# A change to a kernel

A Trainium2 kernel in raw Bass. Each change is traced through the code before it is run; then its result is given, and at the end why.

## The inputs

From the reference program:

~~~python
D_MODEL = 1024
BATCH = 1
SEQ = 256
DEPTH = 2
NSA_HEADS = 8
NSA_KV_GROUPS = 2
NSA_HPG = NSA_HEADS // NSA_KV_GROUPS
NSA_HEAD_DIM = 64
NSA_WIDTH = NSA_HEADS * NSA_HEAD_DIM
NSA_KV_WIDTH = NSA_KV_GROUPS * NSA_HEAD_DIM
NSA_N_KV = 6
CMP_BLOCK = 32
CMP_STRIDE = 16
SEL_BLOCK = 64
SEL_TOP_N = 16
WINDOW = 512
NSA_QBLOCK = 64
POOL_WINDOWS = (2, 4, 8, 16)
POOL_GROUPS = len(POOL_WINDOWS)
POOL_WIDTH = D_MODEL - NSA_WIDTH
POOL_GROUP_DIM = POOL_WIDTH // POOL_GROUPS
A_IN = NSA_WIDTH + NSA_N_KV * NSA_KV_WIDTH + 3 * NSA_HEADS + POOL_WIDTH
GLA_HEADS = 4
GLA_KEY_WIDTH = D_MODEL // 2
GLA_VAL_WIDTH = D_MODEL
GLA_DK = GLA_KEY_WIDTH // GLA_HEADS
GLA_DV = GLA_VAL_WIDTH // GLA_HEADS
GLA_GATE_RANK = 16
GLA_TAU = 16.0
GLA_CHUNK = 64
C_IN = 2 * GLA_KEY_WIDTH + 2 * GLA_VAL_WIDTH + GLA_GATE_RANK
D_FF = 4 * D_MODEL
N_EVEN = (DEPTH + 1) // 2
N_ODD = DEPTH // 2
ALPHA = (2 * DEPTH) ** 0.25
BETA = (8 * DEPTH) ** -0.25
LN_EPS = 1e-5
MASK_VALUE = -1e30
DEPTH_2 = 1
def setup_inputs(seed=0):
    out = dict(first_inputs(seed))
    for name, value in second_inputs(seed + 1).items():
        if name != "x":
            out[name + "_2"] = value
    return out
def setup_inputs(seed=0):
    import zlib
    import numpy as np
    out = dict(_drawn_inputs(seed))
    spreads = {}
    factors = {'a_cmp_pos': 8.0,
     'a_cmp_b1': 21.903,
     'c_gate_b': 5.487,
     'dn_norm_g_2': 2.846,
     'sgu_ln_g_2': 6.026,
     'sgu_ln_b_2': 37.303,
     'spatial_b_2': 2.9,
     'router_group_b_2': 6.204,
     'router_expert_b_2': 32.968,
     'ln2_b_2': 2.858}
    for name, (base, spread) in spreads.items():
        noise = np.random.default_rng([zlib.crc32(name.encode()), seed]).standard_normal(out[name].shape)
        drawn = base * np.exp(spread * noise) if base else spread * noise
        out[name] = __import__('jax').numpy.asarray(drawn.astype(out[name].dtype))
    for name, factor in factors.items():
        out[name] = (out[name] * factor).astype(out[name].dtype)
    return out
~~~

## The kernel

This version passes the check below. Parts that the changes do not touch are left out, as marked.

~~~python
from contextlib import ExitStack
import concourse.bass as bass
from concourse import mybir
ALU = mybir.AluOpType
ACT = mybir.ActivationFunctionType
AX = mybir.AxisListType
F32 = mybir.dt.float32
BF16 = mybir.dt.bfloat16
F32R = mybir.dt.float32r
P = 128
T = 256
TT = T // P
D = 1024
KT = D // P
BANK = 512
# ... lines 16 to 24 left out
NORM_EPS = 1e-6
NEG = -1e30
NCMP = (T - 32) // 16 + 1
# ... lines 28 to 33 stand in the diff
        return ap.broadcast_to(shape)
    with ExitStack() as ctx:
        def sb(name, shape, dt=F32):
            return ctx.enter_context(nc.sbuf_tensor(name, shape, dt))
        sems = {}
        def S(name):
            if name not in sems:
                sems[name] = ctx.enter_context(nc.semaphore(name))
            return sems[name]
        PS = ctx.enter_context(nc.psum_tensor("PS", [P, 8, BANK], F32))
# ... lines 44 to 46 left out
        xt = sb("xt", [P, TT, D])
        x_hi = sb("x_hi", [P, KT, T], F32R)
        x_lo = sb("x_lo", [P, KT, T], F32R)
        o_hi = sb("o_hi", [P, KT, T], F32R)
        o_lo = sb("o_lo", [P, KT, T], F32R)
        res = sb("res", [P, TT, D])
        gb = sb("gb", [P, 2, D])
        ident = sb("ident", [P, P])
        identb = sb("identb", [P, P], BF16)
        maskb = sb("maskb", [P, P], BF16)
        ones = sb("ones", [P, P])
        tri = sb("tri", [P, P])
        tril = sb("tril", [P, P])
        blk = sb("blk", [P, P])
        lvl = sb("lvl", [P, LEVELS, P], BF16)
        lvl0 = sb("lvl0", [P, P])
        cmk = sb("cmk", [P, TT, 16])
        cma = sb("cma", [P, TT, 16])
        hmask = sb("hmask", [P, 4])
        vec = sb("vec", [P, P])
        cw = sb("cw", [P, P])
# ... lines 68 to 75 left out
        st = sb("st", [P, 96])
        AR = sb("AR", [P, 15500])
        cst = sb("cst", [P, 4])
        def carve(off, *dims, p=P):
            n = 1
            for d in dims:
                n *= d
            v = AR[0:p, off:off + n]
            if len(dims) == 1:
                return v
            names = "abcd"[:len(dims)]
            kw = {names[i]: dims[i] for i in range(len(dims) - 1)}
            return v.rearrange(f"p ({' '.join(names)}) -> p {' '.join(names)}", **kw)
# ... lines 89 to 113 left out
        a_rc = carve(9056, 4, T)
# ... lines 115 to 127 left out
        c_la, c_t1 = carve(5120, TT, 512), carve(6144, TT, 512)
# ... lines 129 to 131 left out
        c_rs = carve(8192, 4, T)
# ... lines 133 to 136 left out
        s_q, s_k, s_v = carve(0, 4, T), carve(1024, 4, T), carve(2048, 4, T)
        s_o = s_q
        s_z = res[:].rearrange("p t (k n) -> p (t k) n", n=T)
        DB = 3072
        s_D, s_DT, s_qd, s_B, s_Ti, s_R, s_Y, s_Kb, s_Kd, s_Vb, s_Bl = (carve(DB + i * 1024, TT, 4, P) for i in range(11))
        s_A, s_QK, s_U, s_WT = s_D, s_DT, s_Y, s_Bl
        s_S = carve(DB + 11 * 1024, 2, 4, P)
# ... lines 144 to 150 stand in the diff
        u_u, u_v = carve(4096, TT, D), carve(6144, TT, D)
        u_wT, u_w = carve(8192, 8, P), carve(9216, 8, P)
        s_vn = sb("s_vn", [P, 4, P])
# ... lines 154 to 156 left out
        e_cb = carve(0, NEXP, T)
        e_cT = carve(4096, T, p=NEXP)
# ... lines 159 to 164 left out
        def cols(pre, src, c0, n, first=0):
# ... lines 166 to 168 left out
        def rowsof(pre, src, r0, n, first=0):
# ... lines 170 to 183 left out
        def mlp_stream(l):
            w1, w2 = A["mlp_w1"][l], A["mlp_w2"][l]
# ... lines 186 to 200 left out
        for hb in range(2):
# ... lines 202 to 234 left out
        use, used = {}, [0] * 8
        cmp_used = []
        reached = [0]
        pieces_for = {}
        def claim(pe, name, bank):
            n = used[bank]
            used[bank] += 1
            use[name] = bank, n
            if n:
                pe.wait_ge(S(f"evac{bank}"), n)
            return PS[:, bank, :]
        def close(ins, name, chunk=None):
            bank, n = use[name]
            ins.then_inc(S(f"full{bank}"), 1)
            pieces_for[name] = reached[0]
            if chunk is not None:
                release[chunk] = f"full{bank}", n + 1
# ... lines 252 to 255 left out
        def evacuated(ins, name):
            ins.then_inc(S(f"evac{use[name][0]}"), 1)
        def read_out(eng, name):
            bank, n = use[name]
            eng.wait_ge(S(f"evac{bank}"), n + 1)
        turn = [0]
        def nxt(lo=0, hi=8):
            turn[0] += 1
            return lo + turn[0] % (hi - lo)
        block = ctx.enter_context(nc.Block())
        @block.tensor
        def _(pe):
            passed = [0]
            mm = nc.tensor.matmul
            def spent(ins, chunk):
                passed[0] += 1
                ins.then_inc(S("w_spent"), 1)
                release[chunk] = "w_spent", passed[0]
            def take(chunk):
                m = part[chunk]
                reached[0] = m + 1
                pe.wait_ge(S("pieces_split"), m + 1)
                return m % PARTS
            def products(out, a_hi, a_lo, b_hi, b_lo, first, last):
# ... lines 280 to 293 stand in the diff
                wh, wl = colview(w_hi, n), colview(w_lo, n)
                ps = claim(pe, chunk, nxt(lo, hi))
                for t in range(TT):
                    for k in range(KT):
                        c = slice(t * P, (t + 1) * P)
                        ins = products(ps[:, t * W:(t + 1) * W], x_hi[:, k, c], x_lo[:, k, c], wh[:, k, :], wl[:, k, :], k == 0, k == KT - 1)
                close(ins, chunk, chunk)
            def by_rows(chunk, k0, pre, first, last):
                n = take(chunk)
                wh, wl = rowview(w_hi, n), rowview(w_lo, n)
                for t in range(TT):
                    for half in range(2):
                        if first:
                            claim(pe, (pre, t, half), 2 * t + half)
                        for k in range(2):
                            c, b = slice(t * P, (t + 1) * P), slice(half * BANK, (half + 1) * BANK)
# ... lines 310 to 313 left out
                if not last:
                    spent(ins, chunk)
            def with_x(ps, w, t=None):
                for i, x in enumerate((x_hi, x_lo)):
                    for k in range(KT):
                        if t is None:
                            ins = mm(ps, w[:, k, :], x[:, k, :].bitcast(F32), start=i + k == 0, stop=i * k == KT - 1)
                        else:
                            ins = mm(ps, x[:, k, t * P:(t + 1) * P].bitcast(F32), w[:, k, :], start=i + k == 0, stop=i * k == KT - 1)
                return ins
            def transposes(src, pre, lo=0, hi=8):
                for j in range(4):
                    ps = claim(pe, (pre, j), nxt(lo, hi))
                    for k in (2 * j, 2 * j + 1):
                        for t in range(TT):
                            o = (k - 2 * j) * T + t * P
# ... lines 330 to 350 stand in the diff
                wh, wl = colview(w_hi, n), colview(w_lo, n)
                ps = claim(pe, ("ak", i), nxt())
                for k in range(KT):
                    ins = products(ps[:, 0:T], wh[:, k, 0:P], wl[:, k, 0:P], x_hi[:, k, :], x_lo[:, k, :], k == 0, k == KT - 1)
                close(ins, ("ak", i))
                ps = claim(pe, ("av", i), nxt())
                for t in range(TT):
                    for k in range(KT):
                        c = slice(t * P, (t + 1) * P)
                        ins = products(ps[:, t * P:(t + 1) * P], x_hi[:, k, c], x_lo[:, k, c], wh[:, k, P:W], wl[:, k, P:W], k == 0, k == KT - 1)
# ... lines 361 to 458 left out
            pe.wait_ge(S("o_split"), TT + 2)
            for i in range(2, 4):
# ... lines 461 to 481 stand in the diff
                ps = claim(pe, ("gz", t), nxt())
                ins = mm(ps, c_a[:, t * P:(t + 1) * P], gw2, start=True, stop=True)
                close(ins, ("gz", t))
            for i in range(2):
                by_feature(("gk", i))
            for t in range(TT):
                read_out(pe, ("gz", t))
                ps = claim(pe, ("gb", t), nxt())
                for h in range(4):
                    ins = mm(ps[:, h * P:(h + 1) * P], c_la[:, t, h * P:(h + 1) * P], tri[:], start=True, stop=True)
# ... lines 492 to 494 left out
            for i in range(4):
                by_feature(("gr", i))
# ... lines 497 to 533 left out
            for j in range(2):
                read_out(pe, ("go", 2 * j + 1))
                ps = claim(pe, ("gn", j), nxt())
# ... lines 537 to 539 left out
                close(ins, ("gn", j))
            for i in range(4):
                pe.wait_ge(S("o_split"), TT + 2 + i + 1)
# ... lines 543 to 553 stand in the diff
                mm(ps[:, t * 8:t * 8 + 8], tri[:], s_sc[:, 1, t, :], start=True, stop=True)
            for t in range(TT):
# ... lines 556 to 562 stand in the diff
                    pe.wait_ge(S("qk_squares"), 4 * hb + j + 1)
                    ps = claim(pe, ("qn", hb, j), nxt())
                    ins = mm(ps, ones[:], s_sq[:, j % 2].rearrange("p a b -> p (a b)"), start=True, stop=True)
                    close(ins, ("qn", hb, j))
                if hb == 0:
                    by_feature(("z", 0))
# ... lines 569 to 573 left out
                pe.wait_ge(S("qk_normed"), 4 * hb + 4)
                pe.wait_ge(S("qkv_done"), 6 * hb + 6)
                for t in range(TT):
                    for what, rhs in (("kk", s_k), ("kq", s_q)):
# ... lines 578 to 657 left out
                for j in range(2):
                    pe.wait_ge(S("dn_squares"), 2 * hb + j + 1)
# ... lines 660 to 679 left out
            for t in range(TT):
                pe.wait_ge(S("sgu_v"), t + 1)
                for j in range(2):
                    ps = claim(pe, ("sp", t, j), nxt())
                    for g in range(4):
                        ins = mm(ps[:, g * P:(g + 1) * P], u_wT[:, 4 * j + g, :], u_v[:, t, (4 * j + g) * P:(4 * j + g + 1) * P], start=True, stop=True)
                    close(ins, ("sp", t, j))
            for t in range(TT):
                for j in range(2):
                    read_out(pe, ("sp", t, j))
            transposes(u_u, "gT")
            pe.wait_ge(S("o_split"), TT + 2 + 4 + 4 + 4)
            for i in range(4):
                by_feature(("yg", i), o_hi, o_lo)
            for i in range(4):
# ... lines 695 to 705 stand in the diff
                ins = nc.tensor.transpose(ps[0:NEXP, t * P:(t + 1) * P], e_sm[:, 15, t, :], ident[:])
            close(ins, "ct")
            read_out(pe, "ct")
            for j in range(NEXP // 2):
                ps = claim(pe, ("cb", j), nxt(4, 8))
                for e in (2 * j, 2 * j + 1):
# ... lines 712 to 719 stand in the diff
                    by_rows(("ed", e - 1), 2 * ((e - 1) % 4), "m5", e == 1, e == NEXP)
        @block.vector
        def _(ve):
            v = nc.vector
            steps = [0]
            def after(ins):
                steps[0] += 1
                ins.then_inc(S("vec_step"), 1)
                ve.wait_ge(S("vec_step"), steps[0])
            pieces = [0]
            def split_ahead(n):
                while pieces[0] < min(n + PARTS - 1, len(split)):
                    m = pieces[0]
                    pieces[0] += 1
                    ve.wait_ge(S("hi_split"), m + 1)
                    v.tensor_tensor(w_lo[:, m % PARTS], ring[:, index[split[m]] % RING], w_hi[:, m % PARTS].bitcast(F32), ALU.subtract)\
                        .then_inc(S("pieces_split"), 1)
            def bank(name):
                split_ahead(pieces_for[name])
                return full(ve, name)
            def read(name):
                split_ahead(pieces_for[name])
# ... lines 742 to 748 stand in the diff
            def layer_norm(l, alpha):
                for t in range(TT):
                    if l:
                        ve.wait_ge(S("xt_ready"), TT * (l - 1) + t + 1)
                    for n in range(2):
                        ps = bank((f"m{l}", t, n))
                        r = res[:, t, n * BANK:(n + 1) * BANK]
                        evacuated(v.scalar_tensor_tensor(r, xt[:, t, n * BANK:(n + 1) * BANK], alpha, ps, ALU.mult, ALU.add), (f"m{l}", t, n))
                        read((f"m{l}", t, n))
                        ins = v.bn_stats(st[:, 16 * t + 6 * n:16 * t + 6 * n + 6], r)
# ... lines 759 to 772 stand in the diff
                        for k in (2 * j, 2 * j + 1):
                            o = slice((k - 2 * j) * T, (k - 2 * j + 1) * T)
                            ins = v.tensor_scalar(n_v[:, j, o], ps[:, o], col(f"g{l}", k), col(f"b{l}", k), ALU.mult, ALU.add)
                        evacuated(ins, (f"nT{l}", j))
                        read((f"nT{l}", j))
                        after(v.tensor_copy(hi, n_v[:, j]))
                    else:
                        ve.wait_ge(S("x_hi"), 2 * l + j // 2 + 1)
                    v.tensor_tensor(lo, n_v[:, j], hi.bitcast(F32), ALU.subtract).then_inc(S("x_split"), 1)
            v.memset(rows, 0.0).then_inc(S("rows_zero"), 1)
            v.memset(ones[:], 1.0)
            v.memset(cst[:, 0:1], LN_EPS)
            v.memset(cst[:, 1:2], NORM_EPS)
# ... lines 786 to 802 stand in the diff
                    ins = v.tensor_copy(a_k2[64 * par:64 * par + 64, :, g, :], ps[64 * g:64 * g + 64, :, :, par])
            evacuated(ins, ("acmp", 0))
            read(("acmp", 0))
            read("vec")
            for kv in range(2):
                for h in range(2):
                    ins = v.tensor_tensor(a_kb[:, kv, 8 * h:8 * h + 8], a_k2[:, kv, :, 8 * h:8 * h + 120].rearrange("q g (c p) -> q p g c", p=8),
                                          posc[:, kv, 8 * h:8 * h + 8].unsqueeze(2).unsqueeze(3).broadcast_to([P, 8, 2, NCMP]), ALU.add)
# ... lines 811 to 813 left out
            ve.wait_ge(S("consts"), 1)
            evacuated(v.tensor_tensor(a_vc.rearrange("p i g d -> p i (g d)"), ps[:, P:2 * P].unsqueeze(1).broadcast_to([P, 4, P]),
                                      hmask[:].unsqueeze(2).broadcast_to([P, 4, P]), ALU.mult), "ac2")
# ... lines 817 to 827 left out
            ve.wait_ge(S("c_exp"), 1)
# ... lines 829 to 860 left out
            for t in range(TT):
                ve.wait_ge(S("attn_hi"), t + 1)
# ... lines 863 to 866 left out
            v.memset(cst[:, 2:3], 0.0).then_inc(S("o_split"), TT)
# ... lines 868 to 871 left out
            def feed_forward(l, ln):
                features(ln)
                for c in range(NFF):
# ... lines 875 to 877 left out
                    hi, lo = flat(o_hi[:, k:k + 2]), flat(o_lo[:, k:k + 2])
                    after(v.tensor_copy(hi, h))
                    v.tensor_tensor(lo, h, hi.bitcast(F32), ALU.subtract).then_inc(S("hidden"), 1)
# ... lines 881 to 883 left out
            ve.wait_ge(S("x_split"), 12)
# ... lines 885 to 887 left out
            for t in range(TT):
                ps = bank(("gz", t))
                ve.wait_ge(S("softplus"), t + 1)
# ... lines 891 to 900 left out
            ve.wait_ge(S("gla_scaled"), 1)
# ... lines 902 to 921 left out
            for h in range(4):
                if h % 2 == 0:
                    ve.wait_ge(S("gla_rstd"), h // 2 + 1)
# ... lines 925 to 936 left out
            evacuated(v.tensor_copy(s_ab[:], ps[:, 0:32].rearrange("p (t c) -> p t c", t=TT)), "ab")
            read("ab")
            v.tensor_tensor(y_, s_ab[:, :, 0:8], adt[:, 1:2].broadcast_to([P, TT, 8]), ALU.add).then_inc(S("ab_ready"), 1)
            ve.wait_ge(S("ab_act"), 1)
            ve.wait_ge(S("ab_ready"), 1)
# ... lines 942 to 946 left out
            evacuated(v.tensor_copy(s_sc[:, 2:4].rearrange("p a t h -> p (a t h)"), ps[:, 0:32]), "gc")
            read("gc")
            v.tensor_tensor(f_kd, glast, gcum, ALU.subtract).then_inc(S("gate_diff"), 1)
            ve.wait_ge(S("gate_exp"), 1)
            v.tensor_tensor(f_kb, e_g, beta, ALU.mult)
            for hb in range(2):
                hs = slice(4 * hb, 4 * hb + 4)
                if hb:
                    ve.wait_ge(S("o_split"), TT + 2 + 4 + 2)
                v.memset(s_raw[:, :, :, 0:3], 0.0).then_inc(S("raw_pad"), 1)
                for n in range(6):
                    name = ("qkv"[n // 2], 2 * hb + n % 2)
                    read(name)
                    ve.wait_ge(S("raw_pad"), hb + 1)
                    if n >= 2:
                        ve.wait_ge(S("qkv_done"), 6 * hb + n - 1)
                    first = (n // 2) * 8 + 4 * hb + 2 * (n % 2)
                    for tap in range(3, -1, -1):
                        for m in range(2):
                            o, x = s_acc[:, n % 2, m], s_raw[:, n % 2, m, tap:tap + T]
                            wt = cw[:, tap * 24 + first + m:tap * 24 + first + m + 1]
# ... lines 968 to 972 left out
                            after(ins)
                    ins.then_inc(S("convolved"), 1)
# ... lines 975 to 981 stand in the diff
                    return ap[:, t, hs].unsqueeze(2).broadcast_to([P, 4, P])
                for t in range(TT):
                    v.tensor_tensor(s_M[:, 4 * t:4 * t + 4], tri[:].unsqueeze(1).broadcast_to([P, 4, P]), per_head(g_, t), ALU.mult)\
                        .then_inc(S("gate_rows"), 1)
                for t in range(TT):
                    ps = bank(("GB", hb, t))
                    for h in range(4):
                        o, gc = slice(h * P, (h + 1) * P), gcum[:, t, 4 * hb + h:4 * hb + h + 1]
                        v.tensor_scalar(s_DT[:, t, h], ps[:, o], gc, 0.0, ALU.subtract, ALU.min)
                        ins = v.tensor_scalar(s_D[:, t, h], ps[:, o], gc, 0.0, ALU.subtract, ALU.max)
                    ins.then_inc(S("decay_args"), 1)
                    ve.wait_ge(S("decay_rows"), hb * TT + t + 1)
                    after(v.tensor_copy(s_el[:, :, 2 * t:2 * t + 2], s_qd[:, t].rearrange("p h (c x) -> p h c x", x=CH)[:, :, :, CH - 1]))
                    ins = v.tensor_tensor(s_qd[:, t], s_qd[:, t], s_q[:, :, t * P:(t + 1) * P], ALU.mult)
                    ins.then_inc(S("q_decayed"), 1)
                for t in range(TT):
                    ps = bank(("kk", hb, t))
                    ve.wait_ge(S("decay_masked"), hb * TT + t + 1)
# ... lines 1000 to 1011 left out
                for t in range(TT):
# ... lines 1013 to 1019 left out
                    ve.wait_ge(S("inv_start"), hb * TT + t + 1)
# ... lines 1021 to 1052 left out
                for j in range(2):
                    ve.wait_ge(S("dn_rstd"), 2 * hb + j + 1)
                    o = flat(s_on[:, 2 * j:2 * j + 2])
                    after(v.scalar_tensor_tensor(o, flat(s_o[:, 2 * j:2 * j + 2]), col("dn_g"), s_rn[:, j * BANK:(j + 1) * BANK], ALU.mult, ALU.mult))
                    read(("z", 2 * hb + j))
                    after(v.tensor_tensor(o, o, flat(s_z[:, 4 * hb + 2 * j:4 * hb + 2 * j + 2]), ALU.mult))
                    split_operand(o, 4 * hb + 2 * j)
            for i in range(4):
                ps = bank(("yd", i))
                read(("gd", i))
                evacuated(v.tensor_tensor(flat(s_y[:, 2 * i:2 * i + 2]), ps, flat(s_sg[:, 2 * i:2 * i + 2]), ALU.mult), ("yd", i))
            for i in range(4, 8):
                read(("uv", i))
            for t in range(TT):
                for i in range(2):
                    ins = v.bn_stats(st[:, 16 * t + 6 * i:16 * t + 6 * i + 6], u_v[:, t, i * BANK:(i + 1) * BANK])
# ... lines 1069 to 1077 stand in the diff
                for j in range(2):
                    for i in range(2):
                        read(("uv", 2 * j + i))
# ... lines 1081 to 1084 left out
                    evacuated(ins, ("sp", t, j))
            for j in range(4):
                ve.wait_ge(S("gated_hi"), j + 1)
                ps = bank(("gT", j))
                evacuated(v.tensor_tensor(flat(o_lo[:, 2 * j:2 * j + 2]), ps, flat(o_hi[:, 2 * j:2 * j + 2]).bitcast(F32), ALU.subtract), ("gT", j))
            read(("gT", 3))
            v.memset(cst[:, 2:3], 0.0).then_inc(S("o_split"), 4)
# ... lines 1092 to 1104 left out
            evacuated(v.tensor_tensor(e_lg, ps, brt[:].unsqueeze(1).broadcast_to([P, TT, 20]), ALU.add), "rl")
# ... lines 1106 to 1127 left out
            ve.wait_ge(S("router_exp"), 2)
# ... lines 1129 to 1146 left out
            for e in range(NEXP):
# ... lines 1148 to 1150 left out
                evacuated(v.tensor_tensor(e_uc[:, e % 2], ps, e_cb[:, e:e + 1].broadcast_to([P, 2, T]), ALU.mult), ("eu", e))
# ... lines 1152 to 1155 left out
                hi, lo = flat(o_hi[:, k:k + 2]), flat(o_lo[:, k:k + 2])
                after(v.tensor_copy(hi, flat(e_h[:, e % 2])))
                v.tensor_tensor(lo, flat(e_h[:, e % 2]), hi.bitcast(F32), ALU.subtract).then_inc(S("expert_h"), 1)
            layer_norm(5, ALPHA2)
        @block.scalar
        def _(act):
            a = nc.scalar.activation
            steps = [0]
            def after(ins):
                steps[0] += 1
                ins.then_inc(S("act_step"), 1)
                act.wait_ge(S("act_step"), steps[0])
            pieces = [0]
            def split_ahead(n):
                while pieces[0] < min(n + PARTS - 1, len(split)):
                    m = pieces[0]
                    pieces[0] += 1
                    arrived(act, split[m])
                    if m >= PARTS:
                        sem, value = release[split[m - PARTS]]
                        act.wait_ge(S(sem), value)
                    a(w_hi[:, m % PARTS], ring[:, index[split[m]] % RING], ACT.Copy).then_inc(S("hi_split"), 1)
            def bank(name):
                split_ahead(pieces_for[name])
                return full(act, name)
            def read(name):
                split_ahead(pieces_for[name])
                read_out(act, name)
            def copy(name, out, in_=None, scale=1.0, func=ACT.Copy):
                ps = bank(name)
                evacuated(a(out, ps if in_ is None else in_(ps), func, scale=scale), name)
            def flat(ap):
                return ap.rearrange("p a b -> p (a b)")
# ... lines 1189 to 1199 stand in the diff
                    ps = bank((f"nT{l}", j))
                    for k in (2 * j, 2 * j + 1):
                        o = slice((k - 2 * j) * T, (k - 2 * j + 1) * T)
                        ins = a(n_v[:, j, o], ps[:, o], ACT.Identity, scale=col(f"g{l}", k), bias=col(f"b{l}", k))
                    evacuated(ins, (f"nT{l}", j))
                    read((f"nT{l}", j))
                    a(flat(x_hi[:, 2 * j:2 * j + 2]), n_v[:, j], ACT.Copy).then_inc(S("x_hi"), 1)
            act.wait_ge(S("rows_zero"), 1)
            def load(dst, src):
                loads[0] += 1
                act.dma_start(dst, src).then_inc(S("small"), 16)
            loads = [0]
            for i, (name, l) in enumerate(LN_VECS):
# ... lines 1213 to 1234 left out
            for j in range(4):
                ps = bank(("xT", j))
                a(flat(x_hi[:, 2 * j:2 * j + 2]), ps, ACT.Copy).then_inc(S("x0_hi"), 1)
# ... lines 1238 to 1257 left out
            a(a_sc[:, :, :, 0:NCMP], a_sc[:, :, :, 0:NCMP], ACT.Exp).then_inc(S("c_exp"), 1)
# ... lines 1259 to 1281 left out
            for j in range(2):
                ps = bank(("ap", j))
                for g in (2 * j, 2 * j + 1):
                    o = slice((g - 2 * j) * T, (g - 2 * j + 1) * T)
                    ins = a(a_ps[:, j, o], ps[:, o], ACT.Copy, scale=col("pool_scale", g))
                evacuated(ins, ("ap", j))
            deviations(("m0", 1, 1))
            def feed_forward(l, ln):
                features(ln)
                for c in range(NFF):
                    copy((f"f{l}w1", c), f_h[:, c % 4], func=ACT.Relu)
                deviations((f"m{ln + 1}", 1, 1))
            feed_forward(0, 0)
            features(1)
            for j in range(2):
                copy(("gq", j), flat(c_q[:, 2 * j:2 * j + 2]), scale=float(P) ** -0.5)
# ... lines 1298 to 1304 stand in the diff
            for t in range(TT):
                ps = bank(("gb", t))
                a(flat(c_eb[:, t]), ps, ACT.Exp, scale=1.0 / 16)
                evacuated(a(flat(c_en[:, t]), ps, ACT.Exp, scale=-1.0 / 16), ("gb", t))
# ... lines 1309 to 1314 left out
                copy(("gk2", t), flat(c_k2[:, t]))
            for h in range(4):
                ps = bank(("go", h))
# ... lines 1318 to 1338 stand in the diff
            def silu(hb, n):
# ... lines 1340 to 1359 stand in the diff
                act.wait_ge(S("raw_pad"), hb + 1)
                for n in range(6):
                    if n >= 2:
                        silu(hb, n - 2)
                    copy(("qkv"[n // 2], 2 * hb + n % 2), s_raw[:, n % 2, :, 3:3 + T], lambda ps: ps.rearrange("p (a b) -> p a b", a=2))
# ... lines 1365 to 1372 stand in the diff
                for t in range(TT):
                    ps = bank(("GB", hb, t))
                    act.wait_ge(S("decay_args"), hb * TT + t + 1)
                    evacuated(a(flat(s_qd[:, t]), ps, ACT.Exp), ("GB", hb, t))
                    a(flat(s_DT[:, t]), flat(s_DT[:, t]), ACT.Exp).then_inc(S("decay_rows"), 1)
                    a(flat(s_D[:, t]), flat(s_D[:, t]), ACT.Exp, scale=-1.0).then_inc(S("decay_exp"), 1)
# ... lines 1379 to 1387 left out
                    copy(("U", hb, t), flat(s_U[:, t]))
                    copy(("W", hb, t), flat(s_WT[:, t]))
# ... lines 1390 to 1397 stand in the diff
            for i in (4, 5, 6, 7, 0, 1, 2, 3):
                copy(("uv", i), (u_u if i < 4 else u_v)[:, :, (i % 4) * W:(i % 4 + 1) * W], lambda ps: ps.rearrange("p (t n) -> p t n", t=TT), func=ACT.Gelu)
# ... lines 1400 to 1406 left out
            for j in range(4):
                ps = bank(("gT", j))
# ... lines 1409 to 1414 stand in the diff
            for j in range(NEXP // 2):
                copy(("cb", j), flat(e_cb[:, 2 * j:2 * j + 2]))
            for e in range(NEXP):
                if e >= 2:
                    act.wait_ge(S("expert_h"), e - 1)
                copy(("eg", e), flat(e_sg[:, e % 2]), func=ACT.Silu)
            deviations(("m5", 1, 1))
        @block.gpsimd
        def _(pool):
            gp = nc.gpsimd
            steps = [0]
            def after(ins):
                steps[0] += 1
                ins.then_inc(S("pool_step"), 1)
                pool.wait_ge(S("pool_step"), steps[0])
# ... lines 1430 to 1432 left out
            def load_affine(n):
                for i in range(2):
                    gp.dma_start(gb[:, i, :], AFF[n][i].unsqueeze(0).broadcast_to([P, D])).then_inc(S("affine"), 16)
            def keep(ap, pattern, base, mult, fill=0.0):
                after(gp.affine_select(out=ap, in_=ap, compare_op=ALU.is_ge, fill=fill, base=base, pattern=pattern, channel_multiplier=mult))
# ... lines 1438 to 1451 stand in the diff
                keep(grid(ap, CH), [[CH, P // CH], [0, CH]], CH - 1, -1)
            keep(tri[:], [[1, P]], 0, -1)
            keep(tril[:], [[-1, P]], -1, 1)
            for l in range(LEVELS):
                b = 1 << l
                ap = grid(lvl[:, l], 2 * b)
                keep(ap, [[-2 * b, P // 2 // b], [0, 2 * b]], 0, 1)
                keep(ap, [[2 * b, P // 2 // b], [0, 2 * b]], b - 1, -1)
                keep(ap, [[0, P // 2 // b], [1, 2 * b]], -b, 0)
            keep(grid(lvl0[:], 2), [[-2, P // 2], [0, 2]], -1, 1)
            keep(grid(lvl0[:], 2), [[2, P // 2], [0, 2]], 1, -1)
            keep(grid(lvl0[:], 2), [[0, P // 2], [-1, 2]], 0, 0)
            keep(cmk[:], [[P, TT], [-16, 16]], -31, 1)
            keep(hmask[:], [[-32, 4]], 0, 1)
            keep(hmask[:], [[32, 4]], 31, -1)
            gp.tensor_scalar(cma[:], cmk[:], -1.0, -NEG, ALU.add, ALU.mult).then_inc(S("consts"), 1)
# ... lines 1468 to 1470 left out
            ins.then_inc(S("win_counts"), 1)
            pool.wait_ge(S("win_recip"), 1)
# ... lines 1473 to 1484 left out
            gp.tensor_tensor(a_r, a_r, ua[:, :, 16:E], ALU.subtract).then_inc(S("pooled"), 1)
            def affine(n, l):
                for t in range(TT):
                    pool.wait_ge(S("affine"), 32 * (n + 1))
                    pool.wait_ge(S("normed"), l * TT + t + 1)
                    after(gp.tensor_tensor(xt[:, t, :], res[:, t, :], gb[:, 0, :], ALU.mult))
                    gp.tensor_tensor(xt[:, t, :], xt[:, t, :], gb[:, 1, :], ALU.add).then_inc(S("xt_ready"), 1)
# ... lines 1492 to 1496 left out
            pool.wait_ge(S("x_split"), 12)
            gp.dma_start(gw2[0:16, :], A["c_gate_w2"][0]).then_inc(S("gate_w"), 16)
            gp.dma_start(gw2[16:17, :], A["c_gate_b"]).then_inc(S("gate_w"), 16)
# ... lines 1500 to 1503 left out
            for hb in range(2):
                for t in range(TT):
                    pool.wait_ge(S("decay_exp"), hb * TT + t + 1)
                    gp.tensor_tensor(s_DT[:, t], s_DT[:, t], bmask(tri[:]), ALU.mult)
                    gp.tensor_tensor(s_D[:, t], s_D[:, t], bmask(tril[:]), ALU.mult).then_inc(S("decay_masked"), 1)
                for l in range(1, LEVELS):
                    for t in range(TT):
# ... lines 1511 to 1513 left out
                        gp.tensor_tensor(s_Bl[:, t], s_B[:, t], bmask(lvl[:, l]), ALU.mult).then_inc(S("level_mask"), 1)
            pool.wait_ge(S("o_split"), TT + 2 + 4 + 4)
            gp.dma_start(u_w, A["spatial_w_2"][0].rearrange("g t s -> t g s")).then_inc(S("sp_w"), 16)
# ... lines 1517 to 1519 left out
            for t in range(TT):
# ... lines 1521 to 1523 left out
                gp.tensor_tensor(u_v[:, t, :], u_v[:, t, :], gb[:, 1, :], ALU.add).then_inc(S("sgu_v"), 1)
# ... lines 1525 to 1529 left out
        def _(sp):
            sp.dma_start(xt[:], A["x"][0].rearrange("(t p) d -> p t d", p=P)).then_inc(S("x_in"), 16)
            for n, (name, parts) in enumerate(chunks):
# ... lines 1533 to 1538 left out
                for (p0, pn), src, (k, c) in parts:
# ... lines 1540 to 1544 left out
                    sp.dma_start(dst, src).then_inc(S(f"weights{n % RING}"), 16)
            for t in range(TT):
                sp.wait_ge(S("xt_ready"), 5 * TT + t + 1)
                sp.dma_start(out[0, t * P:(t + 1) * P, :], xt[:, t, :]).then_inc(S("stored"), 16)
# ... lines 1549 to 1568 left out
~~~

## The check

Each version is built for the chip and then run in the instruction-level simulator with its race detector on. The run must end, and the outputs must be finite and agree with the reference within bounds. A version can fail by a data race, a semaphore race, a deadlock, NaN or inf, wrong values, a read of memory that it has not written, or a refusal by the build. The simulator fills memory that was never written with NaN and refuses most reads of bytes that still belong to an earlier tile.

## Change 1, to the kernel above

~~~diff
--- before.py
+++ after.py
@@ -28,6 +28,7 @@
 NFF = 16
 NEXP = 16
 SMALL = 16 * 30
+SPLIT_ORDER = (1, 0, 3, 2)
 LEVELS = 6
 def build(nc, A, out):
     def bc(ap, shape):
@@ -144,7 +145,7 @@
         s_raw = carve(DB, 2, 2, 3 + T)
         s_acc = carve(DB + 1040, 2, 2, T)
         s_sq = carve(DB + 2064, 2, 2, T)
-        s_rn = carve(DB + 3088, 2 * BANK)
+        s_rn = carve(DB + 3088, 4 * BANK)
         s_M = carve(DB + 6 * 1024, 8, P)
         s_on = carve(DB, 4, T)
         s_sg, s_y = carve(0, 8, T), carve(2048, 8, T)
@@ -280,14 +281,19 @@
                 mm(out, a_hi, b_hi, start=first, stop=False, skip_group_check=True)
                 mm(out, a_hi, b_lo, start=False, stop=False, skip_group_check=True)
                 return mm(out, a_lo, b_hi, start=False, stop=last, skip_group_check=True)
-            def by_feature(chunk, a_hi=x_hi, a_lo=x_lo, lo=0, hi=8):
+            def by_feature(chunk, a_hi=x_hi, a_lo=x_lo, lo=0, hi=8, ready=None, layer=None):
                 n = take(chunk)
                 wh, wl = colview(w_hi, n), colview(w_lo, n)
                 ps = claim(pe, chunk, nxt(lo, hi))
+                order = list(range(KT)) if layer is None else [2 * j + i for j in SPLIT_ORDER for i in range(2)]
                 for m in range(2):
-                    for k in range(KT):
+                    for i, k in enumerate(order):
+                        if m == 0 and i % 2 == 0 and ready is not None:
+                            read_out(pe, ready[k // 2])
+                        if m == 0 and i % 2 == 0 and layer is not None:
+                            pe.wait_ge(S("x_split"), 4 * (layer + 1) + i // 2 + 1)
                         c = slice(m * P, (m + 1) * P)
-                        ins = products(ps[:, m * T:(m + 1) * T], wh[:, k, c], wl[:, k, c], a_hi[:, k, :], a_lo[:, k, :], k == 0, k == KT - 1)
+                        ins = products(ps[:, m * T:(m + 1) * T], wh[:, k, c], wl[:, k, c], a_hi[:, k, :], a_lo[:, k, :], i == 0, i == KT - 1)
                 close(ins, chunk, chunk)
             def by_token(chunk, lo=0, hi=8):
                 n = take(chunk)
@@ -330,21 +336,31 @@
                             ins = nc.tensor.transpose(ps[:, o:o + P], src[:, t, k * P:(k + 1) * P], ident[:])
                     close(ins, (pre, j))
             def norm_transposes(l):
-                pe.wait_ge(S("normed"), TT * (l + 1))
-                transposes(res, f"nT{l}", 4, 8)
+                for j in range(4):
+                    claim(pe, (f"nT{l}", j), nxt(4, 8))
+                for t in range(TT):
+                    pe.wait_ge(S("normed"), TT * l + t + 1)
+                    for j in range(4):
+                        ps = PS[:, use[f"nT{l}", j][0], :]
+                        for i in range(2):
+                            k, o = 2 * j + i, i * T + t * P
+                            ins = nc.tensor.transpose(ps[:, o:o + P], res[:, t, k * P:(k + 1) * P], ident[:])
+                        if t == TT - 1:
+                            close(ins, (f"nT{l}", j))
             def x_ready(l):
                 pe.wait_ge(S("x_split"), 4 * (l + 2))
+            pe.wait_ge(S("identity"), 1)
+            pe.wait_ge(S("x_in"), 16)
+            transposes(xt, "xT")
+            by_feature(("aq", 0), ready=[("xT", j) for j in range(4)])
+            x_ready(-1)
+            by_feature(("aq", 1))
             pe.wait_ge(S("consts"), 1)
             pe.wait_ge(S("small"), SMALL)
-            ps = claim(pe, "vec", 0)
+            ps = claim(pe, "vec", nxt())
             nc.tensor.transpose(ps[:, 0:P], rows, ident[:])
             ins = nc.tensor.transpose(ps[:, P:2 * P], rowc, ident[:])
             close(ins, "vec")
-            pe.wait_ge(S("x_in"), 16)
-            transposes(xt, "xT")
-            x_ready(-1)
-            by_feature(("aq", 0))
-            by_feature(("aq", 1))
             by_feature(("acmp", 0))
             for i in range(2):
                 n = take(("akv", i))
@@ -461,21 +477,19 @@
                 by_rows(("aout", i), 2 * i, "m0", False, i == 3)
             def feed_forward(l, ln):
                 norm_transposes(ln)
-                x_ready(ln)
                 for c in range(NFF + 1):
                     if c < NFF:
-                        by_feature((f"f{l}w1", c), lo=4, hi=8)
+                        by_feature((f"f{l}w1", c), lo=4, hi=8, layer=ln if c == 0 else None)
                     if c:
                         pe.wait_ge(S("hidden"), l * NFF + c)
                         by_rows((f"f{l}w2", c - 1), 2 * ((c - 1) % 4), f"m{ln + 1}", c == 1, c == NFF)
             feed_forward(0, 0)
             norm_transposes(1)
-            x_ready(1)
+            by_feature(("gq", 0), layer=1)
             ps = claim(pe, "ga", nxt())
             ins = with_x(ps[0:16, 0:T], wsm)
             close(ins, "ga")
-            for i in range(2):
-                by_feature(("gq", i))
+            by_feature(("gq", 1))
             read_out(pe, "ga")
             pe.wait_ge(S("gate_w"), 32)
             for t in range(TT):
@@ -543,11 +557,12 @@
                 by_rows(("gout", i), 2 * i, "m2", i == 0, i == 3)
             feed_forward(1, 2)
             norm_transposes(3)
-            x_ready(3)
+            by_feature(("q", 0), layer=3)
             ps = claim(pe, "ab", nxt())
             for t in range(TT):
                 ins = with_x(ps[:, t * 16:t * 16 + 16], wsm2, t)
             close(ins, "ab")
+            by_feature(("q", 1))
             pe.wait_ge(S("dn_gates"), 1)
             ps = claim(pe, "gc", nxt())
             for t in range(TT):
@@ -556,7 +571,7 @@
                 ins = mm(ps[:, 16 + t * 8:24 + t * 8], blk[:], s_sc[:, 1, t, :], start=True, stop=True)
             close(ins, "gc")
             for hb in range(2):
-                for name in "qkv":
+                for name in "qkv" if hb else "kv":
                     for i in range(2):
                         by_feature((name, 2 * hb + i))
                 for j in range(4):
@@ -695,11 +710,13 @@
                 pe.wait_ge(S("o_split"), TT + 2 + 4 + 4 + 4 + i + 1)
                 by_rows(("sout", i), 2 * i, "m4", i == 0, i == 3)
             norm_transposes(4)
-            x_ready(4)
+            by_feature(("eg", 0), lo=0, hi=4, layer=4)
             ps = claim(pe, "rl", nxt(4, 8))
             for t in range(TT):
                 ins = with_x(ps[:, t * 32:t * 32 + 20], wrt, t)
             close(ins, "rl")
+            by_feature(("eu", 0), lo=0, hi=4)
+            by_feature(("eg", 1), lo=0, hi=4)
             pe.wait_ge(S("combined"), 1)
             ps = claim(pe, "ct", nxt(4, 8))
             for t in range(TT):
@@ -712,8 +729,9 @@
                     ins = mm(ps[:, (e - 2 * j) * T:(e - 2 * j + 1) * T], ident[0:NEXP, e:e + 1].broadcast_to([NEXP, P]), e_cT[:], start=True, stop=True)
                 close(ins, ("cb", j))
             for e in range(NEXP + 1):
-                if e < NEXP:
+                if 1 < e < NEXP:
                     by_feature(("eg", e), lo=4, hi=8)
+                if 0 < e < NEXP:
                     by_feature(("eu", e), lo=4, hi=8)
                 if e:
                     pe.wait_ge(S("expert_h"), e)
@@ -742,7 +760,7 @@
                 read_out(ve, name)
             def flat(ap):
                 return ap.rearrange("p a b -> p (a b)")
-            def split_operand(src, k, hi=True):
+            def split_operand(src, k):
                 h, lo = flat(o_hi[:, k:k + 2]), flat(o_lo[:, k:k + 2])
                 after(v.tensor_copy(h, src))
                 v.tensor_tensor(lo, src, h.bitcast(F32), ALU.subtract).then_inc(S("o_split"), 1)
@@ -759,14 +777,14 @@
                     after(ins)
                     v.bn_aggr(st[:, 16 * t + 12:16 * t + 14], st[:, 16 * t:16 * t + 12]).then_inc(S("variance"), 1)
                 for t in range(TT):
-                    ve.wait_ge(S("rstd"), n_norm[0] * TT + t + 1)
-                    ve.wait_ge(S("variance"), n_norm[0] * TT + t + 1)
-                    v.tensor_scalar(res[:, t, :], res[:, t, :], st[:, 16 * t + 12:16 * t + 13], st[:, 16 * t + 14:16 * t + 15],
+                    ve.wait_ge(S("deviation"), n_norm[0] * TT + t + 1)
+                    after(v.reciprocal(st[:, 16 * t + 15:16 * t + 16], st[:, 16 * t + 14:16 * t + 15]))
+                    v.tensor_scalar(res[:, t, :], res[:, t, :], st[:, 16 * t + 12:16 * t + 13], st[:, 16 * t + 15:16 * t + 16],
                                     ALU.subtract, ALU.mult).then_inc(S("normed"), 1)
                 n_norm[0] += 1
             n_norm = [0]
             def features(l):
-                for j in (1, 0, 3, 2):
+                for j in SPLIT_ORDER:
                     hi, lo = flat(x_hi[:, 2 * j:2 * j + 2]), flat(x_lo[:, 2 * j:2 * j + 2])
                     if j % 2:
                         ps = bank((f"nT{l}", j))
@@ -786,17 +804,17 @@
             v.memset(a_g1v, 0.0)
             v.memset(a_pc, 0.0)
             v.memset(a_u[0][:, :, 0:16], 0.0).then_inc(S("vec_consts"), 1)
-            ve.wait_ge(S("win_counts"), 1)
-            v.reciprocal(a_rc, a_rc).then_inc(S("win_recip"), 1)
-            ps = bank("vec")
-            v.tensor_copy(vec[:], ps[:, 0:P])
-            evacuated(v.tensor_copy(cw[:], ps[:, P:2 * P]), "vec")
             for j in range(4):
                 ve.wait_ge(S("x0_hi"), j + 1)
                 ps = bank(("xT", j))
                 evacuated(v.tensor_tensor(flat(x_lo[:, 2 * j:2 * j + 2]), ps, flat(x_hi[:, 2 * j:2 * j + 2]).bitcast(F32), ALU.subtract), ("xT", j))
                 read(("xT", j))
             v.memset(cst[:, 2:3], 0.0).then_inc(S("x_split"), 4)
+            ve.wait_ge(S("win_counts"), 1)
+            v.reciprocal(a_rc, a_rc).then_inc(S("win_recip"), 1)
+            ps = bank("vec")
+            v.tensor_copy(vec[:], ps[:, 0:P])
+            evacuated(v.tensor_copy(cw[:], ps[:, P:2 * P]), "vec")
             ps = bank(("acmp", 0)).rearrange("p (v n e) -> p v n e", v=2, e=2)
             for par in range(2):
                 for g in range(2):
@@ -975,7 +993,7 @@
                 for n in range(4):
                     ve.wait_ge(S("qk_rnorm"), 4 * hb + n + 1)
                     x = flat((s_q if n < 2 else s_k)[:, 2 * (n % 2):2 * (n % 2) + 2])
-                    v.scalar_tensor_tensor(x, x, float(P) ** -0.5 if n < 2 else 1.0, s_rn[:, (n % 2) * BANK:(n % 2) * BANK + BANK],
+                    v.scalar_tensor_tensor(x, x, float(P) ** -0.5 if n < 2 else 1.0, s_rn[:, n * BANK:(n + 1) * BANK],
                                            ALU.mult, ALU.mult).then_inc(S("qk_normed"), 1)
                 ve.wait_ge(S("qk_normed"), 4 * hb + 4)
                 def per_head(ap, t):
@@ -1069,9 +1087,9 @@
                 after(ins)
                 v.bn_aggr(st[:, 16 * t + 12:16 * t + 14], st[:, 16 * t:16 * t + 12]).then_inc(S("variance"), 1)
             for t in range(TT):
-                ve.wait_ge(S("rstd"), n_norm[0] * TT + t + 1)
-                ve.wait_ge(S("variance"), n_norm[0] * TT + t + 1)
-                v.tensor_scalar(u_v[:, t, :], u_v[:, t, :], st[:, 16 * t + 12:16 * t + 13], st[:, 16 * t + 14:16 * t + 15],
+                ve.wait_ge(S("deviation"), n_norm[0] * TT + t + 1)
+                after(v.reciprocal(st[:, 16 * t + 15:16 * t + 16], st[:, 16 * t + 14:16 * t + 15]))
+                v.tensor_scalar(u_v[:, t, :], u_v[:, t, :], st[:, 16 * t + 12:16 * t + 13], st[:, 16 * t + 15:16 * t + 16],
                                 ALU.subtract, ALU.mult).then_inc(S("sgu_normed"), 1)
             n_norm[0] += 1
             for t in range(TT):
@@ -1189,11 +1207,10 @@
             n_norm = [0]
             def deviations(name):
                 split_ahead(pieces_for[name])
+                a(cst[:, 3:4], cst[:, 0:1], ACT.Sqrt)
                 for t in range(TT):
                     act.wait_ge(S("variance"), n_norm[0] * TT + t + 1)
-                    r = st[:, 16 * t + 14:16 * t + 15]
-                    after(a(r, st[:, 16 * t + 13:16 * t + 14], ACT.Ln, bias=cst[:, 0:1]))
-                    a(r, r, ACT.Exp, scale=-0.5).then_inc(S("rstd"), 1)
+                    a(st[:, 16 * t + 14:16 * t + 15], st[:, 16 * t + 13:16 * t + 14], ACT.Sqrt, bias=cst[:, 0:1]).then_inc(S("deviation"), 1)
                 n_norm[0] += 1
             def features(l):
                 for j in (0, 2):
@@ -1298,7 +1315,10 @@
             for t in range(TT):
                 ps = bank(("gz", t))
                 after(a(c_t1[:, t, :], ps, ACT.Abs))
-                after(a(c_t1[:, t, :], c_t1[:, t, :], ACT.Exp, scale=-1.0))
+            for t in range(TT):
+                ins = a(c_t1[:, t, :], c_t1[:, t, :], ACT.Exp, scale=-1.0)
+            after(ins)
+            for t in range(TT):
                 a(c_t1[:, t, :], c_t1[:, t, :], ACT.Ln, bias=1.0).then_inc(S("softplus"), 1)
             for j in range(2):
                 copy(("gk", j), flat(c_k[:, 2 * j:2 * j + 2]))
@@ -1318,21 +1338,24 @@
                 a(flat(c_o[:, 2 * h:2 * h + 2]), ps, ACT.Copy)
                 evacuated(a(flat(c_sq[:, 2 * h:2 * h + 2]), ps, ACT.Square), ("go", h))
             for j in range(2):
+                ps = bank(("gn", j))
+                evacuated(a(flat(c_rs[:, 2 * j:2 * j + 2]), ps, ACT.Ln, scale=1.0 / T, bias=cst[:, 0:1]), ("gn", j))
+            for j in range(2):
+                read(("gn", j))
                 r = flat(c_rs[:, 2 * j:2 * j + 2])
-                ps = bank(("gn", j))
-                evacuated(a(r, ps, ACT.Ln, scale=1.0 / T, bias=cst[:, 0:1]), ("gn", j))
-                read(("gn", j))
                 a(r, r, ACT.Exp, scale=-0.5).then_inc(S("gla_rstd"), 1)
             deviations(("m2", 1, 1))
             feed_forward(1, 2)
             features(3)
             beta, g_, gcum, glast, f_kd, e_g, f_kb, y_ = (s_sc[:, i] for i in range(8))
+            split_ahead(pieces_for["ab"])
             act.wait_ge(S("ab_ready"), 1)
             after(a(f_kb, y_, ACT.Abs))
             after(a(f_kb, f_kb, ACT.Exp, scale=-1.0))
             a(f_kb, f_kb, ACT.Ln, bias=1.0)
             a(adt[:, 0], adt[:, 0], ACT.Exp)
             a(beta, s_ab[:, :, 8:16], ACT.Exp, scale=-1.0).then_inc(S("ab_act"), 1)
+            split_ahead(pieces_for["gc"])
             act.wait_ge(S("gate_diff"), 1)
             a(e_g, gcum, ACT.Exp)
             a(f_kd, f_kd, ACT.Exp).then_inc(S("gate_exp"), 1)
@@ -1340,20 +1363,20 @@
                 act.wait_ge(S("convolved"), 6 * hb + n + 1)
                 dst = (s_q, s_k, s_v)[n // 2]
                 a(flat(dst[:, 2 * (n % 2):2 * (n % 2) + 2]), flat(s_acc[:, n % 2]), ACT.Silu).then_inc(S("qkv_done"), 1)
-            def rnorm(what, hb, n, N, src, scale, sums, out, taken):
-                if n < N:
-                    if n >= 2:
-                        bank((what, hb, n - 2))
-                    a(flat(s_sq[:, n % 2]), flat(src(n)), ACT.Square).then_inc(S(sums), 1)
-                if n:
-                    m = n - 1
-                    if m >= 2:
-                        act.wait_ge(S(taken), hb * N + m - 1)
-                    r = s_rn[:, (m % 2) * BANK:(m % 2) * BANK + BANK]
-                    ps = bank((what, hb, m))
-                    evacuated(a(r, ps, ACT.Ln, scale=scale, bias=cst[:, 1:2]), (what, hb, m))
+            def rnorm(what, hb, N, src, scale, sums, out):
+                def r(m):
+                    return s_rn[:, m * BANK:(m + 1) * BANK]
+                for n in range(N + 1):
+                    if n < N:
+                        if n >= 2:
+                            bank((what, hb, n - 2))
+                        a(flat(s_sq[:, n % 2]), flat(src(n)), ACT.Square).then_inc(S(sums), 1)
+                    if n:
+                        ps = bank((what, hb, n - 1))
+                        evacuated(a(r(n - 1), ps, ACT.Ln, scale=scale, bias=cst[:, 1:2]), (what, hb, n - 1))
+                for m in range(N):
                     read((what, hb, m))
-                    a(r, r, ACT.Exp, scale=-0.5).then_inc(S(out), 1)
+                    a(r(m), r(m), ACT.Exp, scale=-0.5).then_inc(S(out), 1)
             for hb in range(2):
                 if hb:
                     act.wait_ge(S("o_split"), TT + 2 + 4 + 2)
@@ -1365,8 +1388,7 @@
                 silu(hb, 4)
                 silu(hb, 5)
                 act.wait_ge(S("qkv_done"), 6 * hb + 6)
-                for n in range(5):
-                    rnorm("qn", hb, n, 4, lambda n: (s_q if n < 2 else s_k)[:, 2 * (n % 2):2 * (n % 2) + 2], 1.0, "qk_squares", "qk_rnorm", "qk_normed")
+                rnorm("qn", hb, 4, lambda n: (s_q if n < 2 else s_k)[:, 2 * (n % 2):2 * (n % 2) + 2], 1.0, "qk_squares", "qk_rnorm")
                 if hb == 0:
                     act.wait_ge(S("xt_ready"), 4 * TT)
                     copy(("z", 0), flat(s_z[:, 0:2]), func=ACT.Silu)
@@ -1390,8 +1412,7 @@
                 for n in range(NCH):
                     copy(("ot", hb, n), s_o[:, :, n * CH:(n + 1) * CH], lambda ps: ps[:, 0:T].rearrange("p (h t) -> p h t", h=4))
                 read(("ot", hb, NCH - 1))
-                for n in range(3):
-                    rnorm("dn", hb, n, 2, lambda n: s_o[:, 2 * n:2 * n + 2], 1.0 / P, "dn_squares", "dn_rstd", "none")
+                rnorm("dn", hb, 2, lambda n: s_o[:, 2 * n:2 * n + 2], 1.0 / P, "dn_squares", "dn_rstd")
             act.wait_ge(S("o_split"), TT + 2 + 4 + 4)
             for i in range(4):
                 copy(("gd", i), flat(s_sg[:, 2 * i:2 * i + 2]), func=ACT.Sigmoid)
@@ -1409,6 +1430,7 @@
                 a(flat(o_hi[:, 2 * j:2 * j + 2]), ps, ACT.Copy).then_inc(S("gated_hi"), 1)
             deviations(("m4", 1, 1))
             features(4)
+            split_ahead(pieces_for["rl"])
             for i, k in enumerate((3, 7)):
                 act.wait_ge(S("router_arg"), i + 1)
                 a(e_sm[:, k, :, 0:4], e_sm[:, k, :, 0:4], ACT.Exp).then_inc(S("router_exp"), 1)
@@ -1438,14 +1460,15 @@
             load_affine(0)
             def grid(ap, b):
                 return ap.rearrange("p (k b) -> p k b", b=b)
-            for ap in (ident[:], tri[:], tril[:], blk[:], lvl0[:], cmk[:], hmask[:], lvl[:]):
+            after(gp.memset(ident[:], 1.0))
+            keep(ident[:], [[-1, P]], 0, 1)
+            keep(ident[:], [[1, P]], 0, -1)
+            gp.tensor_copy(identb[:], ident[:]).then_inc(S("identity"), 1)
+            for ap in (tri[:], tril[:], blk[:], lvl0[:], cmk[:], hmask[:], lvl[:]):
                 ins = gp.memset(ap, 1.0)
             gp.memset(caus, 0.0)
             after(gp.iota(a_ci.bitcast(mybir.dt.int32), pattern=[[1, T]], base=1, channel_multiplier=0))
-            keep(ident[:], [[-1, P]], 0, 1)
-            keep(ident[:], [[1, P]], 0, -1)
             keep(caus, [[-1, P]], 0, 1, NEG)
-            gp.tensor_copy(identb[:], ident[:])
             gp.tensor_copy(maskb[:], caus)
             for ap in (tri[:], tril[:], blk[:]):
                 keep(grid(ap, CH), [[-CH, P // CH], [0, CH]], 0, 1)
~~~

### Trace

1. The hunks, in diff order.
- `SPLIT_ORDER = (1, 0, 3, 2)` is a new constant.
- `s_rn` grows from 1024 to 2048 columns of `AR`.
- `by_feature` gains `ready` and `layer`: per-pair waits on `evac*` or `x_split`, and a permuted k order.
- `norm_transposes` claims four banks, then runs t outermost.
- The opening PE sequence becomes identity, xT, aq0, aq1, vec, with vec on `nxt()`.
- `gq0` precedes `ga`; `q0` precedes `ab` and `q1` precedes `gc`; `eg0`, `eu0`, `eg1` run early in banks 0-3.
- Vector: reciprocal of a deviation into `st` column 15, and xT work ahead of vec.
- Scalar: `deviations` uses Sqrt and a dummy write of `cst[:, 3:4]`; softplus, `gn` and `rnorm` are regrouped; three `split_ahead` calls are added.
- Pool: `ident` and `identb` are built first, with semaphore `identity`.

2. `s_rn`, in words: DB is 3072. `s_raw` is 3072..4108, `s_acc` 4112..5136, `s_sq` 5136..6160, `s_rn` 6160..8208. AR has 15500, and `s_M` starts at 9216. The new tail overlaps `s_Ti` (7168..8192) and 16 words of `s_R` (from 8192). Could those be live? At hb=1 the Scalar queue first waits `o_split` for `TT + 2 + 4 + 2`, raised by hb=0's last `split_operand`, after the inverse work. After the tail is read, Vector waits `qk_normed` 4*hb+4 before it starts the decay chain, which feeds the masks and inverse. The printed order closes the overlap.

3. `by_feature` with `layer`: the order is k = 2,3,0,1,6,7,4,5. For i = 0, 2, 4, 6 it waits `x_split` 4*(layer+1)+1, +2, +3, +4. `features` raises `x_split` once per j in the same order on one engine, after a base of 4 and four per earlier layer. For layer 4: 21, 22, 23, 24, and the first is pair j=1, k=2,3. Each x_lo subtract follows its x_hi. Does m=1's start clear m=0's sums? The Trainium skill's PSUM page says `first_mm` clears bits over the bank and leaves data; m=0 is finished by then. It closes.

4. With `ready`, `read_out(pe, ("xT", j))` waits the evacuation by the x_lo subtract, which itself waited `x0_hi`. Both halves are in place. `aq1` waits `x_split` 4, signalled after all four.

5. `norm_transposes`: four successive `nxt(4, 8)` values are distinct. It waits `normed` TT*l+1, then TT*l+2; each is raised once per t. Vector may still write `res[:, 1]` while the PE reads `res[:, 0]`: different bytes. `close` happens only at t=1, so no reader enters a bank while the PE writes it.

6. Opening order: is `ident` ready at xT? `after(gp.memset(ident...))`, two `keep` calls, each waited, then the copy carrying `identity`. Yes. Banks: xT 1-4, aq0 5, aq1 6, vec 7, acmp 0. Vector's xT work takes lo piece 0 provided PARTS is at least 2; the piece for aq1 comes at the latest at `bank("vec")`, whose `split_ahead(2)` runs before its full wait. `win_counts` comes from Pool and was awaited before the xT work previously, so it cannot need that work. No cycle appears. Where `rows` and `rowc` lie is left out, so whether an early aq copy lands on them is undetermined. Later `nxt()` banks shift by one; `claim` still waits each bank's earlier evacuation.

7. Deviations: the dummy Sqrt reads `cst[:, 0:1]` before any variance wait. Is the memset ordered? Scalar has earlier waited on PE banks whose matmuls waited `pieces_split`, raised by Vector after its memsets. Column 3 exists and no printed line reads it. `deviation` follows the wait on `variance`, so dropping Vector's own variance wait loses nothing. The reciprocal is under `after`, as the skill's Vector page demands for a scalar read by the next instruction. Column 16t+15 is at most 31 and clear of bn columns 0..13 and column 14.

8. gz: Abs is waited per t; the Exp pair is followed by `after(ins)` on the last, with the Scalar queue strict FIFO; then Ln per t. Needing `("gz", 1)` before softplus 1 is harmless, since the PE issues both gz before reading any out.

9. `gn`: Scalar needs gn1 before the first Exp; the PE's gn1 needs only `("go", 3)` evacuated, by an earlier Scalar instruction. Vector's `gla_rstd` waits 1 and 2 still arrive in order.

10. `rnorm`, N=4: n=0 and 1 square; n=2 waits bank 0 before reusing `s_sq` slot 0; n=3 waits bank 1; n=4 takes only the Ln of m=3. Four Exps follow, each after `read`. The dropped `taken` wait guarded slot reuse, and with N=4 each m owns a slot (m=3 ends at word 8208). N=2 uses the first two. Slots rewritten at dn follow `decay_args`, which Vector raises after its normed reads; hb=1's rewrite follows `o_split`.

11. Pieces around `ab`: `pieces_for["ab"]` is q0's index plus 1, so both splitters reach q1 with PARTS at least 2. `split_ahead("gc")` reaches one further; its release is q0's full bank, already issued. Scalar calls it before waiting `gate_diff`, so Vector's lo split at `bank("gc")` gets its hi half. Claims q0, ab, q1, gc, k0, k1, v0, v1 take eight distinct banks.

12. eg0, eu0, eg1 take three different banks of 0-3; rl takes the turn between the first two. rl's split gives eu0 at the latest. Does eg1 block `combined`? Its hi piece comes at the latest at Scalar's `cb` `split_ahead` after the router Exps, its lo at the latest at Vector's `bank("ct")` after the combining; neither needs a later PE instruction. In the loop e=0 issues nothing, e=1 issues eu1 then ed0: chunk order stays eg0, eu0, eg1, eu1, ed0. ed0 claims banks 0-3 after eg1's copy, which has no `expert_h` wait at e=1. It closes.

13. No printed fault survives. The riskiest access is the wider `s_rn` over `s_Ti` and `s_R`, closed by the `o_split` and `qk_normed` waits; what remains open is the unseen placement of `rows` and the shifted banks in the omitted attention part. The forecast is a pass.

Verdict before the run: it passes the check (chance of passing: 80 in 100).

### Result

The version passed the check.

## Why change 1 passed

A near version deadlocked:

~~~text
DeadlockException: Deadlock detected!
simulate(): machine quiescent with 24 timeline(s) still parked — deadlock:
  core 0 I-10154: parked on SemWait { wait: SyncWait { sync_type: semaphore, id: 150, ant_name: Some("hi_split"), wait_mode: sem_ge_imm, wait_value: Some(94), wait_reg: None }, receive_overhead_ns: 7 }
  core 0 I-11920: parked on SemWait { wait: SyncWait { sync_type: semaphore, id: 164, ant_name: Some("ab_ready"), wait_mode: sem_ge_imm, wait_value: Some(1), wait_reg: None }, receive_overhead_ns: 8 }
[cut]
~~~

From that version to this one:

~~~diff
--- before.py
+++ after.py
@@ -1349,4 +1349,5 @@
             features(3)
             beta, g_, gcum, glast, f_kd, e_g, f_kb, y_ = (s_sc[:, i] for i in range(8))
+            split_ahead(pieces_for["ab"])
             act.wait_ge(S("ab_ready"), 1)
             after(a(f_kb, y_, ACT.Abs))
@@ -1355,4 +1356,5 @@
             a(adt[:, 0], adt[:, 0], ACT.Exp)
             a(beta, s_ab[:, :, 8:16], ACT.Exp, scale=-1.0).then_inc(S("ab_act"), 1)
+            split_ahead(pieces_for["gc"])
             act.wait_ge(S("gate_diff"), 1)
             a(e_g, gcum, ACT.Exp)
~~~

The change moves `by_feature(("q", 0), layer=3)` ahead of the `ab` matmuls. `close` records `pieces_for[name] = reached[0]`, so `pieces_for["ab"]` now counts one piece more than the `nT3` banks. Vector's read of `ab` runs `split_ahead(pieces_for["ab"])`, which waits `hi_split` for that further piece before `ab_ready` can be raised. Only Scalar raises `hi_split`, in its own `split_ahead`.

In the near version Scalar went from `features(3)` straight to `act.wait_ge(S("ab_ready"), 1)`. Vector needed the hi half before raising `ab_ready`, and Scalar needed `ab_ready` before making it. The message shows both ends: `hi_split` at 94 (`m` = 93) and `ab_ready` at 1. It does not name the engines; by the code they are Vector and likely Scalar.

`split_ahead(pieces_for["ab"])` before the wait breaks the cycle. `split_ahead(pieces_for["gc"])` does the same for `gate_diff` after `("q", 1)`; removing that line alone is not run.

Before the change `ab` preceded both q chunks, so it required no piece beyond those of `nT3`. The deciding rule comes from the code, and the message confirms it: Scalar must produce every hi piece Vector will demand before waiting on Vector's result.

On a chip. No chip run of this version is shown, and a pass in the simulator leaves that open.

The trace in hindsight. Step 11 decided it: "Scalar calls it before waiting `gate_diff`, so Vector's lo split at `bank("gc")` gets its hi half" is the real argument. It spells this out for `gc` but for `ab` says just that "both splitters reach q1", without naming the cycle through `ab_ready`. Step 13 ranked the wider `s_rn` as riskiest; its words 6160 to 8208 recount correctly. Steps 6, 11 and 12 lean on `PARTS`, whose value is left out, and step 6 also on the placement of `rows`. The pass settles, in the simulator, step 13's doubts about `rows` and the shifted banks.

To carry over. When a change moves a weight-consuming matmul ahead of a result that one engine reads and another waits on, recount the pieces recorded for that result and check that the engine making the first halves issues them before its wait.
